# A change to a kernel

A Trainium2 kernel in Tile. Each change is traced through the code before it is run; then its result is given, and at the end why.

## The inputs

From the reference program:

~~~python
D_MODEL = 1024
BATCH = 1
SEQ = 256
DEPTH = 2
EPS = 1e-6
CHUNK = 128
RET_HEADS = 4
RET_DK = 256
RET_DV = 512
RET_QK = RET_HEADS * RET_DK
RET_V = RET_HEADS * RET_DV
ROPE_BASE = 10000.0
SSD_INNER = 2 * D_MODEL
SSD_HEADDIM = 64
SSD_HEADS = SSD_INNER // SSD_HEADDIM
SSD_GROUPS = 4
SSD_HPG = SSD_HEADS // SSD_GROUPS
SSD_STATE = 128
SSD_CONV = 4
SSD_BC = SSD_GROUPS * SSD_STATE
SSD_CONV_CH = SSD_INNER + 2 * SSD_BC
D_FF = -(-8 * D_MODEL // (3 * 256)) * 256
IN_SIZES = (RET_QK, RET_QK, RET_V, RET_V, SSD_INNER, SSD_CONV_CH, SSD_HEADS, D_MODEL, D_MODEL)
D_IN = sum(IN_SIZES)
kernel_name = "hybrid_retention_ssd_gated_block"
_drawn_inputs = setup_inputs
def setup_inputs(seed: int = 0) -> dict:
    key = jax.random.key(seed)
    ks = jax.random.split(key, 20)
    f32 = jnp.float32
    def nrm(k, shape, fan_in):
        return jax.random.normal(k, shape, f32) * (fan_in ** -0.5)
    def gain(k, shape):
        return 1.0 + 0.02 * jax.random.normal(k, shape, f32)
    dt0 = jnp.exp(jax.random.uniform(ks[6], (DEPTH, SSD_HEADS), f32, math.log(1e-3), math.log(1e-1)))
    dt_bias = dt0 + jnp.log(-jnp.expm1(-dt0))
    a_log = jnp.log(jax.random.uniform(ks[7], (DEPTH, SSD_HEADS), f32, 1.0, 16.0))
    return {
        "x": jax.random.normal(ks[0], (BATCH, SEQ, D_MODEL), f32),
        "norm_mix_w": gain(ks[1], (DEPTH, D_MODEL)),
        "w_in": nrm(ks[2], (DEPTH, D_MODEL, D_IN), D_MODEL),
        "ret_out": nrm(ks[3], (DEPTH, RET_V, D_MODEL), RET_V),
        "conv_w": nrm(ks[4], (DEPTH, SSD_CONV, SSD_CONV_CH), SSD_CONV),
        "conv_b": 0.02 * jax.random.normal(ks[5], (DEPTH, SSD_CONV_CH), f32),
        "dt_bias": dt_bias,
        "a_log": a_log,
        "d_skip": gain(ks[8], (DEPTH, SSD_HEADS)),
        "ssd_norm_w": gain(ks[9], (DEPTH, SSD_INNER)),
        "ssd_out": nrm(ks[10], (DEPTH, SSD_INNER, D_MODEL), SSD_INNER),
        "w_o": nrm(ks[11], (DEPTH, D_MODEL, D_MODEL), D_MODEL),
        "norm_ffn_w": gain(ks[12], (DEPTH, D_MODEL)),
        "w_gate_up": nrm(ks[13], (DEPTH, D_MODEL, 2 * D_FF), D_MODEL),
        "w_down": nrm(ks[14], (DEPTH, D_FF, D_MODEL), D_FF),
        "final_norm_w": gain(ks[15], (D_MODEL,)),
    }
def setup_inputs(seed=0):
    import zlib
    import numpy as np
    out = dict(_drawn_inputs(seed))
    spreads = {}
    factors = {'conv_b': 2.757,
     'd_skip': 6.259,
     'ssd_norm_w': 3.775,
     'norm_ffn_w': 2.963,
     'final_norm_w': 2.86}
    for name, (base, spread) in spreads.items():
        noise = np.random.default_rng([zlib.crc32(name.encode()), seed]).standard_normal(out[name].shape)
        drawn = base * np.exp(spread * noise) if base else spread * noise
        out[name] = __import__('jax').numpy.asarray(drawn.astype(out[name].dtype))
    for name, factor in factors.items():
        out[name] = (out[name] * factor).astype(out[name].dtype)
    return out
~~~

## The kernel

This version passes the check below. Parts that the changes do not touch are left out, as marked.

~~~python
import math
from contextlib import ExitStack
from heapq import heappop, heappush
import concourse.bass as bass
import concourse.tile as tile
from concourse import mybir
from concourse._compat import with_exitstack
F32 = mybir.dt.float32
F32R = mybir.dt.float32r
AF = mybir.ActivationFunctionType
ALU = mybir.AluOpType
PSUM = bass.MemoryType.PSUM
DRAM = bass.MemoryType.DRAM
P = 128
D = 1024
SEQ = 256
NT = 2
DEPTH = 2
EPS = 1e-6
RH, DK, DV = 4, 256, 512
SG, HPG, HD = 4, 8, 64
NH = SG * HPG
M2 = NT * NH
FF = 2816
NPAIR = FF // 512
C_Q, C_K, C_V, C_G, C_Z, C_X, C_DT, C_GR, C_GS = 0, 1024, 2048, 4096, 6144, 8192, 11264, 11296, 12320
NB = 24
K_ID, K_GT, K_LE, K_COS, K_SIN, K_DEC = 0, 128, 256, 640, 896, 1152
K_N = K_DEC + RH * SEQ
class Op:
    def __init__(self, eng, cost, fn, pr, table=None):
        self.eng, self.cost, self.fn, self.pr, self.table = eng, cost, fn, pr, table
class Event:
    def __init__(self):
        self.src, self.waiters, self.value = None, [], None
class Sem:
    def __init__(self, n):
        self.free, self.waiters = [(0.0, None)] * n, []
class Stream:
    def __init__(self, gen):
        self.gen, self.value, self.eng, self.after = gen, None, None, []
class Flow:
    TABLE = 1283.0
    HOP = {
        "pe": {"pe": 0.0, "act": 197.0, "dve": 197.0, "pool": 197.0, "sp": 100.0},
        "act": {"pe": 271.0, "act": 153.0, "dve": 142.0, "pool": 170.0, "sp": 100.0},
        "dve": {"pe": 256.0, "act": 128.0, "dve": 127.0, "pool": 155.0, "sp": 100.0},
        "pool": {"pe": 200.0, "act": 75.0, "dve": 74.0, "pool": 75.0, "sp": 100.0},
        "sp": {"pe": 0.0, "act": 0.0, "dve": 0.0, "pool": 0.0, "sp": 0.0},
    }
    def __init__(self):
        self.now, self.seq, self.live = 0.0, 0, 0
        self.events, self.ready = [], {}
        self.busy, self.table, self.cur = set(), None, None
        self.dma_free = 0.0
    def _push(self, t, what, arg):
        self.seq += 1
        heappush(self.events, (t, self.seq, what, arg))
    def _mark(self):
        return (self.now, self.cur.eng if self.cur else None)
    def spawn(self, gen):
        self.live += 1
        p = Stream(gen)
        if self.cur:
            p.eng = self.cur.eng
            p.after = [self._mark()]
        self._push(self.now, "go", p)
    def transfer(self, nbytes):
        start = max(self.now + 650.0, self.dma_free)
        self.dma_free = start + nbytes / 360.0
        return self.dma_free + 1200.0 - self.now
    def set(self, ev, value=None):
        ev.src, ev.value = self._mark(), value
        for p in ev.waiters:
            p.value = value
            p.after.append(ev.src)
            self._push(self.now, "go", p)
        ev.waiters = []
    def release(self, sem):
        if sem.waiters:
            p = sem.waiters.pop(0)
            p.after.append(self._mark())
            self._push(self.now, "go", p)
        else:
            sem.free.append(self._mark())
    def _step(self, p):
# ... lines 87 to 94 left out
        self.cur = None
        if isinstance(req, Op):
            t = max([self.now] + [a + self.HOP[e][req.eng] for a, e in p.after if e])
            p.after = []
            self._push(t, "ready", (req, p))
        elif isinstance(req, Event):
            if req.src:
                p.value = req.value
                p.after.append(req.src)
                self._push(self.now, "go", p)
            else:
                req.waiters.append(p)
        elif isinstance(req, Sem):
            if req.free:
                p.after.append(req.free.pop(0))
                self._push(self.now, "go", p)
            else:
                req.waiters.append(p)
        else:
            p.after = []
            self._push(self.now + req, "go", p)
    def run(self):
        while self.events:
            self.now = self.events[0][0]
            while self.events and self.events[0][0] <= self.now:
# ... lines 120 to 122 left out
                elif what == "ready":
                    self.ready.setdefault(arg[0].eng, []).append((seq, *arg))
                else:
                    self.busy.discard(arg)
            for eng, ops in self.ready.items():
                if not ops or eng in self.busy:
                    continue
                best = min(ops, key=lambda o: (o[1].pr + self._loads(o[1]), o[0]))
                ops.remove(best)
                _, op, p = best
# ... lines 133 to 137 left out
                p.after.append((self.now + cost, eng))
                self.busy.add(eng)
                self._push(self.now + cost, "free", eng)
                self._push(self.now + cost, "go", p)
        assert not self.live, f"{self.live} streams never ended"
    def _loads(self, op):
        return float(op.table is not None and self.table is not None and op.table != self.table)
TABLES = {AF.Exp: "exp", AF.Silu: "silu", AF.Sigmoid: "sigmoid"}
# ... lines 146 to 150 left out
    ssd_out, w_o, norm_ffn_w, w_gate_up, w_down, final_norm_w, consts, out,
):
    nc = tc.nc
    HB, RB, TAIL, WARM = 6, 4, 5, 2
    cp = ctx.enter_context(tc.tile_pool(name="cp", bufs=1))
    wp = ctx.enter_context(tc.tile_pool(name="wp", bufs=HB))
    big = ctx.enter_context(tc.tile_pool(name="big", bufs=4))
    tp = ctx.enter_context(tc.tile_pool(name="tp", bufs=2))
    sp = ctx.enter_context(tc.tile_pool(name="sp", bufs=2))
    accp = ctx.enter_context(tc.tile_pool(name="accp", bufs=4, space=PSUM))
    trp = ctx.enter_context(tc.tile_pool(name="trp", bufs=2, space=PSUM))
    smp = ctx.enter_context(tc.tile_pool(name="smp", bufs=2, space=PSUM))
    drp = ctx.enter_context(tc.tile_pool(name="drp", bufs=2, space=DRAM))
    fl = Flow()
    def act(n, pr, out, in_, func, psum=False, **kw):
        ptr = sum(hasattr(kw.get(a), "shape") for a in ("scale", "bias"))
        cost = 0.833 * n + (50 if psum else 92) + 93 * ptr + (95 if "accum_out" in kw else 0)
        return Op("act", cost, lambda: nc.scalar.activation(out=out, in_=in_, func=func, **kw),
                  pr, TABLES.get(func))
    def dve(n, pr, fn):
        return Op("dve", 1.04 * n + 69, fn, pr)
    def tt(n, pr, out, in0, in1, op):
        return dve(n, pr, lambda: nc.vector.tensor_tensor(out=out, in0=in0, in1=in1, op=op))
    def stt(n, pr, out, in0, scalar, in1, op0, op1):
        return Op("dve", 1.04 * n + 130, lambda: nc.vector.scalar_tensor_tensor(
            out=out, in0=in0, scalar=scalar, in1=in1, op0=op0, op1=op1), pr)
    def ts(n, pr, out, in0, s1, s2, op0, op1=None):
        kw = {} if op1 is None else {"op1": op1}
        return Op("dve", 0.52 * n + 70, lambda: nc.vector.tensor_scalar(
            out=out, in0=in0, scalar1=s1, scalar2=s2, op0=op0, **kw), pr)
    def pool(n, pr, out, in0, in1, op):
        cost = 470 if op == ALU.pow else 2.09 * n + 155
        return Op("pool", cost, lambda: nc.gpsimd.tensor_tensor(out=out, in0=in0, in1=in1, op=op), pr)
    def pe(cost, pr, fn):
        return Op("pe", cost, fn, pr)
    def mm_cost(n, fp32=False):
        return max(n * (4 if fp32 else 1) / 2.4 + 2.5, 109)
    def pooled(pool_, shape, dt, tag, bufs):
        sem = Sem(bufs)
        return sem, lambda name=tag: pool_.tile(list(shape), dt, tag=tag, name=name, bufs=bufs)
    accS, new_acc = pooled(accp, (P, 512), F32, "acc", 4)
    trS, new_tr = pooled(trp, (P, 512), F32, "tr", 2)
    smS, new_sm = pooled(smp, (P, 512), F32, "sm", 2)
    rawS, new_raw = pooled(wp, (P, D), F32, "raw", RB)
    hlS = Sem(HB)
    caS, new_ca = pooled(tp, (P, 2, SEQ), F32, "ca", 2)
    cbS, new_cb = pooled(tp, (P, 2, SEQ), F32, "cb", 2)
    silS, new_sil = pooled(tp, (P, 512), F32, "sil", 3)
    sxS, new_sx = pooled(tp, (P, 512), F32, "sx", 4)
    segS, new_seg = pooled(tp, (P, HPG, P), F32, "seg", 2)
    wbS, new_wb = pooled(tp, (P, D), F32, "wb", 1)
    prS, cbmS = Sem(1), Sem(2)
    bigS = {k: Sem(4) for k in ("A", "C", "D", "Y", "xT")}
    def new_big(tag, dt, shape=(P, 4, SEQ)):
        return big.tile(list(shape), dt, tag=tag, name=tag)
    h = [cp.tile([P, D], F32, tag=f"h{t}", name=f"h{t}") for t in range(NT)]
    cst = cp.tile([P, K_N], F32, tag="cst", name="cst")
    ident = cst[:, K_ID : K_ID + P]
    gt = cst[:, K_GT : K_GT + P]
    le = cst[:, K_LE : K_LE + P]
    ones = cst[:, K_LE + P : K_LE + 2 * P]
    cos = cst[:, K_COS : K_COS + SEQ]
    sin = cst[:, K_SIN : K_SIN + SEQ]
    mhalf = cp.tile([P, 2], F32, tag="mhalf", name="mhalf")
    jobs = []
    specs = []
    def add_job(srcs):
        evs = []
        for src, k, n in srcs:
            ev = Event()
            evs.append(ev)
            specs.append((src, k, n, ev, len(jobs)))
        jobs.append(evs)
    def rows(w, k0, k, n0, n):
        return (w[k0 : k0 + k * P, n0 : n0 + n].rearrange("(k p) n -> p k n", p=P), k, n)
    def tm_srcs(w, n0, n=512, kper=2):
        return [rows(w, k0, kper, n0, n) for k0 in range(0, D, kper * P)]
    def fm_srcs(w, n0):
        return [rows(w, k0, 4, n0, 256) for k0 in range(0, D, 4 * P)]
    def out_srcs(w):
        return [rows(w, k0, 1, 0, D) for k0 in range(0, w.shape[0], P)]
    first_pieces, rest_pieces = Event(), Event()
    def feeder():
        for i, (src, k, n, ev, job) in enumerate(specs):
            if i == 4:
                fl.set(first_pieces)
                yield rest_pieces
            yield rawS
            def load():
                raw = new_raw()
                nc.sync.dma_start(out=raw[:, : k * n].rearrange("p (k n) -> p k n", k=k), in_=src)
                return raw
            raw = yield Op("sp", 450, load, job)
            fl.spawn(splitter(raw, k, n, ev, job, fl.transfer(512 * k * n)))
    def splitter(raw, k, n, ev, job, landed):
        yield landed
        yield hlS
        m = k * n
        pr = job - 0.7
        def split_h():
            wh = wp.tile([P, D], F32R, tag="wh", name="wh")
            nc.scalar.activation(out=wh[:, :m], in_=raw[:, :m], func=AF.Copy)
            return wh
        wh = yield Op("act", 0.833 * m + 92, split_h, pr)
        def split_l():
            wl = wp.tile([P, D], F32R, tag="wl", name="wl")
            nc.vector.tensor_tensor(out=wl[:, :m], in0=raw[:, :m], in1=wh[:, :m].bitcast(F32), op=ALU.subtract)
            return wl
        wl = yield Op("dve", 1.04 * m + 69, split_l, pr)
        fl.release(rawS)
        fl.set(ev, (wh[:, :m].rearrange("p (k n) -> p k n", k=k), wl[:, :m].rearrange("p (k n) -> p k n", k=k)))
    def mm3(ps, lh, ll, rh, rl, first, last):
        nc.tensor.matmul(ps, lhsT=lh, rhs=rh, start=first, stop=False)
        nc.tensor.matmul(ps, lhsT=lh, rhs=rl, start=False, stop=False)
        nc.tensor.matmul(ps, lhsT=ll, rhs=rh, start=False, stop=last)
    class Operand:
        def __init__(self, n, tags):
            self.n, self.tags = n, tags
            self.parts = [None] * n
            self.ready = [[Event() for _ in range(NT)] for _ in range(n)]
        def take(self, i):
            tag = self.tags[i]
            if self.parts[i] is None:
                self.parts[i] = Event()
                yield bigS[tag]
                yield bigS[tag]
                fl.set(self.parts[i], (new_big(tag, F32R), new_big(tag, F32R)))
            else:
                yield self.parts[i]
        def at(self, i):
            return self.parts[i].value
        def drop(self, i):
            fl.release(bigS[self.tags[i]])
            fl.release(bigS[self.tags[i]])
    def transposed(src, n, dst, i, t, pr):
        yield from dst.take(i)
        yield trS
        def emit():
            ps = new_tr()
            for j in range(n):
                nc.tensor.transpose(out=ps[:, j * P : (j + 1) * P], in_=src[:, j * P : (j + 1) * P], identity=ident)
            return ps[:, : n * P].rearrange("p (j t) -> p j t", j=n)
        v = yield pe(110 * n, pr, emit)
        dh, dl = (a[:, :n, t * P : (t + 1) * P] for a in dst.at(i))
        yield act(n * P, pr, dh, v, AF.Copy, psum=True)
        yield tt(n * P, pr, dl, v, dh.bitcast(F32), ALU.subtract)
        fl.release(trS)
        fl.set(dst.ready[i][t])
    def power(ms, n, pr, tag, bufs):
        r = sp.tile([P, 2], F32, tag=tag, name=tag, bufs=bufs)
        yield pool(n, pr, r[:, :n], ms[:, :n], mhalf[:, :n], ALU.pow)
        return r
    def small2(tag, bufs=6):
        return sp.tile([P, 2], F32, tag=tag, name=tag, bufs=bufs)
    def load_wb(src, pr):
        yield wbS
        def emit():
            w = new_wb()
            nc.gpsimd.dma_start(out=w, in_=src.partition_broadcast(P))
            return w
        w = yield Op("pool", 1050, emit, pr)
        yield 4000.0
        return w
    class Norm:
        def __init__(self, w):
            self.xT = Operand(2, ["xT", "xT"])
            self.w, self.wb, self.left = w, [Event(), Event()], 4
            self.rstd = [Event() for _ in range(NT)]
            self.ss = [None, None]
        def start(self, pr):
            wb = yield from load_wb(self.w, pr)
            for e in self.wb:
                fl.set(e, wb)
        def half(self, t, n, pr):
            nsl = slice(n * 512, (n + 1) * 512)
            fl.spawn(self.square(t, n, pr))
            wb = yield self.wb[n]
            yield silS
            xn = new_sil()
            yield tt(512, pr, xn, h[t][:, nsl], wb[:, nsl], ALU.mult)
            self.left -= 1
            if not self.left:
                fl.release(wbS)
            yield from transposed(xn, 4, self.xT, n, t, pr)
            fl.release(silS)
        def square(self, t, n, pr):
# ... lines 337 to 341 left out
            junk = new_sil()
            yield act(512, pr + (0.5 if pr < 0 else 0.05), junk, h[t][:, nsl], AF.Square, scale=1.0 / 32.0, accum_out=ss[:, n : n + 1])
            fl.release(silS)
            if n == 0:
# ... lines 346 to 348 left out
            ms = small2("ms")
            yield ts(1, pr, ms[:, :1], ss[:, 0:1], ss[:, 1:2], EPS, ALU.add, ALU.add)
            r = yield from power(ms, 1, pr, "rstd", 6)
            fl.set(self.rstd[t], r[:, :1])
    at_job = [0]
    def tm_job(xT, post, n=512, kper=2, token_outer=False):
# ... lines 355 to 358 left out
        if not token_outer:
            order.sort(key=lambda tk: tk[1])
        acc = [None] * NT
        for t, k in order:
# ... lines 363 to 367 left out
            def emit():
                if k == 0:
                    acc[t] = new_acc()
                xh, xl = xT.at(k // 4)
                mm3(acc[t][:, :n], xh[:, k % 4, tsl], xl[:, k % 4, tsl], wh[:, k % kper, :], wl[:, k % kper, :], k == 0, k == 7)
# ... lines 373 to 375 left out
            if k == 7:
                fl.spawn(post(t, acc[t], j))
    def fm_job(xT, post):
        j = at_job[0]
# ... lines 380 to 382 left out
        ps = None
        for b in range(2):
            fsl = slice(b * P, (b + 1) * P)
            for k in range(8):
# ... lines 387 to 389 left out
                def emit():
                    a = new_acc() if ps is None else ps
                    xh, xl = xT.at(k // 4)
                    mm3(a[:, b * SEQ : (b + 1) * SEQ], wh[:, k % 4, fsl], wl[:, k % 4, fsl],
                        xh[:, k % 4, :], xl[:, k % 4, :], k == 0, k == 7)
                    return a
                ps = yield pe(3 * mm_cost(256), j + 0.5, emit)
                if b == 1 and k % 4 == 3:
                    fl.release(hlS)
        fl.spawn(post(ps, j))
    def out_job(op, nk, post, head=0):
        j = at_job[0]
# ... lines 402 to 409 left out
            def emit():
                if acc[t][n] is None:
                    acc[t][n] = new_acc()
                gh, gl = op.at(k // 4)
                tsl = slice(t * P, (t + 1) * P)
                nsl = slice(n * 512, (n + 1) * 512)
                mm3(acc[t][n], gh[:, k % 4, tsl], gl[:, k % 4, tsl], wh[:, 0, nsl], wl[:, 0, nsl], k == 0, k == nk - 1)
# ... lines 417 to 430 left out
        for t in range(NT):
            for n in range(2):
                for k in range(nk - TAIL, nk):
                    yield from part(t, n, k)
                    if t == 1 and n == 1:
                        fl.release(hlS)
                        if k % 4 == 3 or k == nk - 1:
                            op.drop(k // 4)
                fl.spawn(post(t, n, acc[t][n], j))
    def add_layer_jobs(l):
        for c in range(4):
            add_job(tm_srcs(w_in[l], C_V + 512 * c, kper=1 if l == c == 0 else 2))
        for c in range(3):
            add_job(tm_srcs(w_in[l], C_DT + 352 * c, 352))
# ... lines 445 to 464 left out
    def params(l, done):
        cvr = sp.tile([P, P], F32, tag="cvr", name="cvr", bufs=1)
        prm = sp.tile([P, 3, NH], F32, tag="prm", name="prm", bufs=1)
        def emit():
            nc.gpsimd.dma_start(out=cvr[0:96, :], in_=conv_w[l].rearrange("i (b c) -> (i b) c", c=P))
            nc.gpsimd.dma_start(out=cvr[96:120, :], in_=conv_b[l].rearrange("(b c) -> b c", c=P))
            for i, s in enumerate((dt_bias, a_log, d_skip)):
                nc.gpsimd.dma_start(out=prm[:, i, :], in_=s[l].partition_broadcast(P))
        yield 9000.0
        yield Op("pool", 5200, emit, 0)
        yield 3000.0
        yield smS
        def tr():
            ps = new_sm()
            nc.tensor.transpose(out=ps[:, :120], in_=cvr[:120, :], identity=ident[:120, :120])
            return ps
        ps = yield pe(110, 0, tr)
        cv = sp.tile([P, 5, NB], F32, tag="cv", name="cv", bufs=1)
        yield dve(120, 0, lambda: nc.vector.tensor_copy(out=cv.rearrange("p i b -> p (i b)"), in_=ps[:, :120]))
        fl.release(smS)
        fl.set(done, (cv, prm))
    def layer(l, mix, nxt):
        xT = mix.xT
        par = Event()
        fl.spawn(params(l, par))
        v_ev = [[Event() for _ in range(NT)] for _ in range(RH)]
        v_t = [None] * RH
        def v_post(c):
            def post(t, ps, j):
                if t == 0:
                    v_t[c] = Event()
                    yield bigS["A"]
                    yield bigS["Y"]
                    fl.set(v_t[c], (new_big("A", F32R, (P, NT, DV)), new_big("Y", F32R, (P, NT, DV))))
                vh, vl = yield v_t[c]
                r = yield mix.rstd[t]
                yield act(512, j, vh[:, t, :], ps, AF.Identity, psum=True, scale=r)
                yield stt(512, j, vl[:, t, :], ps, r, vh[:, t, :].bitcast(F32), ALU.mult, ALU.subtract)
                fl.release(accS)
                fl.set(v_ev[c][t])
            return post
        for c in range(RH):
            first = l == c == 0
            yield from tm_job(xT, v_post(c), kper=1 if first else 2, token_outer=l > 0 and c == 0)
        rr_ev = Event()
        def token_rows():
# ... lines 511 to 514 left out
            dg = tp.tile([P, P], F32, tag="ca", name="dg", bufs=2)
            for t in range(NT):
                r = yield mix.rstd[t]
                yield ts(P, pr, dg, ident, r, None, ALU.mult)
                def emit():
                    if not box:
                        box.append(new_sm())
                    nc.tensor.matmul(box[0][:, t * P : (t + 1) * P], lhsT=ones, rhs=dg, start=True, stop=True)
                yield pe(mm_cost(P, True), pr, emit)
            fl.release(caS)
            rr = tp.tile([P, 3, SEQ], F32, tag="rr", name="rr", bufs=1)
            ps = box[0][:, :SEQ]
            yield dve(256, pr, lambda: nc.vector.tensor_copy(out=rr[:, 0, :], in_=ps))
            yield tt(256, pr, rr[:, 1, :], cos, ps, ALU.mult)
            yield tt(256, pr, rr[:, 2, :], sin, ps, ALU.mult)
            fl.release(smS)
            fl.set(rr_ev, rr)
        fl.spawn(token_rows())
        dps = sp.tile([P, M2], F32, tag="dps", name="dps", bufs=1)
        dt_ev = [Event() for _ in range(NT)]
        sgr, sgr_ev = [None] * NT, [[Event() for _ in range(3)] for _ in range(NT)]
        def gr_post(c):
            def post(t, ps, j):
                r = yield mix.rstd[t]
                lo = NH if c == 0 else 0
                if lo:
                    _, prm = yield par
                    yield stt(NH, j, dps[:, t * NH : (t + 1) * NH], ps[:, :NH], r, prm[:, 0, :], ALU.mult, ALU.add)
                    fl.set(dt_ev[t])
                    yield bigS["D"]
                    sgr[t] = new_big("D", F32, (P, D))
                o = 352 * c + lo - NH
                yield act(352 - lo, j, sgr[t][:, o : o + 352 - lo], ps[:, lo:352], AF.Sigmoid, psum=True, scale=r)
                fl.release(accS)
                fl.set(sgr_ev[t][c])
            return post
        steps_ev = Event()
        def small(tag):
            return sp.tile([P, M2], F32, tag=tag, name=tag, bufs=1)
        def v3(a):
            return a.rearrange("p (t h) -> p t h", t=NT)
        def steps():
            pr = at_job[0] + 1
            _, prm = yield par
            ea = sp.tile([P, NH], F32, tag="ea", name="ea", bufs=1)
            yield dt_ev[0]
            yield dt_ev[1]
            ax, sr, pol, dtt, la = small("ax"), small("sr"), small("pol"), small("dtt"), small("la")
            n = M2
            yield stt(n, pr, ax, dps, -1.0, dps, ALU.mult, ALU.max)
            yield act(n, pr, ax, ax, AF.Exp, scale=-1.0)
            yield act(NH, pr, ea, prm[:, 1, :], AF.Exp)
            yield ts(n, pr, sr, ax, 2.0, None, ALU.add)
            yield dve(6 * n, pr, lambda: nc.vector.reciprocal(out=sr, in_=sr))
            yield tt(n, pr, sr, ax, sr, ALU.mult)
            yield tt(n, pr, ax, sr, sr, ALU.mult)
            cf = [2.0 / (2 * i + 1) for i in range(9)]
            yield ts(n, pr, pol, ax, cf[8], cf[7], ALU.mult, ALU.add)
            for i in range(6, -1, -1):
                yield tt(n, pr, pol, pol, ax, ALU.mult)
                yield ts(n, pr, pol, pol, cf[i], None, ALU.add)
            yield tt(n, pr, pol, pol, sr, ALU.mult)
            yield stt(n, pr, dtt, dps, 0.0, pol, ALU.max, ALU.add)
            yield stt(n, pr, v3(la), v3(dtt), -1.0, ea.unsqueeze(1).broadcast_to([P, NT, NH]), ALU.mult, ALU.mult)
            yield 1200.0
            yield smS
            def sums():
                ps = new_sm()
                nc.tensor.matmul(ps[:, :M2], lhsT=le, rhs=la, start=True, stop=True)
                nc.tensor.matmul(ps[:, M2 : M2 + NH], lhsT=gt, rhs=la[:, :NH], start=True, stop=True)
                return ps
            ps = yield pe(240, pr, sums)
            acs, dec = small("acs"), small("dec")
            yield dve(n, pr, lambda: nc.vector.tensor_copy(out=acs, in_=ps[:, :M2]))
            yield act(n, pr, dec, ps[:, NH : M2 + NH], AF.Exp, psum=True)
            fl.release(smS)
            yield smS
            def sums_t():
                ps = new_sm()
                for t in range(NT):
                    nc.tensor.matmul(ps[:NH, t * P : (t + 1) * P], lhsT=la[:, t * NH : (t + 1) * NH], rhs=le,
                                     start=True, stop=True)
                return ps
            ps = yield pe(430, pr, sums_t)
            acsT = sp.tile([NH, NT, P], F32, tag="acsT", name="acsT", bufs=1)
            yield act(SEQ, pr, acsT, ps[:NH, :SEQ].rearrange("p (t i) -> p t i", t=NT), AF.Copy, psum=True)
            fl.release(smS)
            def out_dma():
                dr = drp.tile([NT, NH, P], F32, tag="acs", name="acs")
                nc.sync.dma_start(out=dr.rearrange("t h i -> h t i"), in_=acsT)
                return dr
            dr = yield Op("sp", 100, out_dma, pr)
            yield 2500.0
            fl.set(steps_ev, (dtt, acs, dec, dr))
        for c in range(3):
            if c == 1:
                fl.spawn(steps())
            yield from tm_job(xT, gr_post(c), 352)
        ret_ev = [Event() for _ in range(RH)]
        def rotary(dst, done):
            def post(ps, j):
                rr = yield rr_ev
                pv = ps.rearrange("p (b t) -> p b t", b=2)
                d = yield dst
                yield caS
                yield cbS
                tcx, tsx = new_ca(), new_cb()
                yield tt(512, j, tcx, pv, rr[:, 1, :].unsqueeze(1).broadcast_to([P, 2, SEQ]), ALU.mult)
                yield tt(512, j, tsx, pv, rr[:, 2, :].unsqueeze(1).broadcast_to([P, 2, SEQ]), ALU.mult)
                fl.release(accS)
                yield pool(SEQ, j, d[:, 0, :], tcx[:, 0, :], tsx[:, 1, :], ALU.subtract)
                yield pool(SEQ, j, d[:, 1, :], tsx[:, 0, :], tcx[:, 1, :], ALU.add)
                fl.release(caS)
                fl.release(cbS)
                fl.set(done)
            return post
        def retention(hd, dst, q_ev, k_ev):
            pr = at_job[0]
            yield q_ev
            yield k_ev
            q, k = dst.value[:, 0:2, :], dst.value[:, 2:4, :]
            yield smS
            def scores():
                ps = new_sm()
                for b in range(2):
                    nc.tensor.matmul(ps[:, :SEQ], lhsT=k[:, b, :P], rhs=q[:, b, :], start=b == 0, stop=b == 1)
                for b in range(2):
                    nc.tensor.matmul(ps[:, SEQ : SEQ + P], lhsT=k[:, b, P:], rhs=q[:, b, P:], start=b == 0, stop=b == 1)
                return ps
            ps = yield pe(1290, pr, scores)
            fl.release(bigS["C"])
            yield prS
            yield caS
            yield cbS
            prb = tp.tile([P, 3 * P], F32, tag="pr", name="pr", bufs=1)
            ph = tp.tile([P, 3 * P], F32R, tag="ca", name="ph", bufs=2)
            pl = tp.tile([P, 3 * P], F32R, tag="cb", name="pl", bufs=2)
            dec = cst[:, K_DEC + hd * SEQ : K_DEC + (hd + 1) * SEQ]
            yield tt(SEQ, pr, prb[:, :SEQ], ps[:, :SEQ], dec, ALU.mult)
            yield tt(P, pr, prb[:, SEQ:], ps[:, SEQ : SEQ + P], dec[:, :P], ALU.mult)
            fl.release(smS)
            yield act(3 * P, pr, ph, prb, AF.Copy)
            yield tt(3 * P, pr, pl, prb, ph.bitcast(F32), ALU.subtract)
            for t in range(NT):
                yield v_ev[hd][t]
            vh, vl = v_t[hd].value
            yield smS
            yield smS
            def mix0():
                y = new_sm("y0")
                mm3(y, ph[:, :P], pl[:, :P], vh[:, 0, :], vl[:, 0, :], True, True)
                return y
            def mix1():
                y = new_sm("y1")
                mm3(y, ph[:, P : 2 * P], pl[:, P : 2 * P], vh[:, 0, :], vl[:, 0, :], True, False)
                mm3(y, ph[:, 2 * P :], pl[:, 2 * P :], vh[:, 1, :], vl[:, 1, :], False, True)
                return y
# ... lines 672 to 680 left out
            for t, y in enumerate((y0, y1)):
                yield act(512, pr, yt[:, t, :], y, AF.Square, psum=True, accum_out=ss[:, t : t + 1])
                yield act(512, pr, yt[:, t, :], y, AF.Copy, psum=True)
                fl.release(smS)
            ms = small2("ms")
            yield ts(2, pr, ms, ss, 1.0 / DV, EPS, ALU.mult, ALU.add)
            r = yield from power(ms, 2, pr, "rr2", 6)
            fl.set(ret_ev[hd], (yt, r))
        for hd in range(RH):
            dst, q_ev, k_ev = Event(), Event(), Event()
            def slot(dst):
                yield bigS["C"]
                fl.set(dst, new_big("C", F32))
            fl.spawn(slot(dst))
            yield from fm_job(xT, rotary_half(rotary, dst, 0, q_ev))
            yield from fm_job(xT, rotary_half(rotary, dst, 1, k_ev))
            fl.spawn(retention(hd, dst, q_ev, k_ev))
        def conv(ps, blk, dst, pr):
            cv, _ = yield par
# ... lines 700 to 703 left out
            u, cvt = new_ca(), new_cb()
            yield tt(512, pr, u, pv, rr[:, 0, :].unsqueeze(1).broadcast_to([P, 2, SEQ]), ALU.mult)
            fl.release(accS)
            def col(i, b):
                return cv[:, i, blk + b : blk + b + 1]
            def first():
                for b in range(2):
                    nc.scalar.activation(out=cvt[:, b, :], in_=u[:, b, :], func=AF.Identity, scale=col(3, b), bias=col(4, b))
            def tap(s):
                for b in range(2):
                    nc.vector.scalar_tensor_tensor(out=cvt[:, b, s:], in0=u[:, b, : SEQ - s], scalar=col(3 - s, b),
                                                   in1=cvt[:, b, s:], op0=ALU.mult, op1=ALU.add)
            yield Op("act", 980, first, pr)
            for s in range(1, 4):
                yield Op("dve", 790, lambda: tap(s), pr)
            yield act(512, pr, dst, cvt, AF.Silu)
            fl.release(caS)
            fl.release(cbS)
        bc = [Event(), Event()]
        bc_ev = [[Event(), Event()] for _ in range(2)]
        def bc_post(w, jj):
            def post(ps, j):
                if jj == 0:
                    yield bigS["D"]
                    fl.set(bc[w], new_big("D", F32))
                d = yield bc[w]
                yield from conv(ps, 16 + 4 * w + 2 * jj, d[:, 2 * jj : 2 * jj + 2, :], j)
                fl.set(bc_ev[w][jj])
            return post
        for w in range(2):
            for jj in range(2):
                yield from fm_job(xT, bc_post(w, jj))
        xs_t = [Event() for _ in range(SG)]
        xs_ev = [[Event(), Event()] for _ in range(SG)]
        ys_ev = [Event() for _ in range(SG)]
        cb_left = [SG]
        def xs_post(g, jj):
            def post(ps, j):
                if jj == 0:
                    yield bigS["C"]
                    fl.set(xs_t[g], new_big("C", F32, (P, NT, 512)))
                xs = yield xs_t[g]
                yield sxS
                sT = new_sx("sT").rearrange("p (b t) -> p b t", b=2)
                yield from conv(ps, 4 * g + 2 * jj, sT, j)
                yield trS
                def emit():
                    tps = new_tr()
                    for t in range(NT):
                        for b in range(2):
                            nc.tensor.transpose(out=tps[:, (2 * t + b) * P : (2 * t + b + 1) * P],
                                                in_=sT[:, b, t * P : (t + 1) * P], identity=ident)
                    return tps
                tps = yield pe(440, j, emit)
                yield act(512, j, xs[:, :, jj * 256 : (jj + 1) * 256], tps.rearrange("p (t c) -> p t c", t=NT),
                          AF.Copy, psum=True)
                fl.release(sxS)
                fl.release(trS)
                fl.set(xs_ev[g][jj])
            return post
        def hb(col, o, g):
            return col[:, o + g * HPG : o + (g + 1) * HPG].unsqueeze(2).broadcast_to([P, HPG, HD])
        def h3(a):
            return a.rearrange("p (h d) -> p h d", d=HD)
        def ssd_group(g):
            pr = at_job[0]
            lp = j_g + g
            dtt, acs, dec, dr = yield steps_ev
            _, prm = yield par
            for w in range(2):
                yield bc_ev[w][g // 2]
            bT, cT = bc[0].value, bc[1].value
            yield cbmS
            yield smS
            def scores():
                ps = new_sm("cps")
                nc.tensor.matmul(ps[:, :SEQ], lhsT=bT[:, g, :P], rhs=cT[:, g, :], start=True, stop=True)
                nc.tensor.matmul(ps[:, SEQ : SEQ + P], lhsT=bT[:, g, P:], rhs=cT[:, g, P:], start=True, stop=True)
                return ps
            ps = yield pe(650, pr, scores)
            cb = sp.tile([P, 3, P], F32, tag="cbm", name="cbm")
            yield tt(3 * P, lp, cb, ps[:, : 3 * P].rearrange("p (b i) -> p b i", b=3),
                     cst[:, K_LE : K_LE + 3 * P].rearrange("p (b i) -> p b i", b=3), ALU.mult)
            fl.release(smS)
            cb_left[0] -= 1
            if not cb_left[0]:
                fl.release(bigS["D"])
                fl.release(bigS["D"])
            for e in xs_ev[g]:
                yield e
            xs = xs_t[g].value
            x0_ev = Event()
            for t in range(NT):
                fl.spawn(ssd_chunk(g, t, lp, pr, dtt, acs, dec, dr, prm, cb, xs, x0_ev))
        def ssd_chunk(g, t, lp, pr, dtt, acs, dec, dr, prm, cb, xs, x0_ev):
            yield segS
            def bring():
                sg = new_seg()
                nc.sync.dma_start(out=sg, in_=dr[t, g * HPG : (g + 1) * HPG, :].partition_broadcast(P))
                return sg
            sg = yield Op("sp", 1500, bring, lp)
            yield 2500.0
            c0 = t * NH + g * HPG
            yield Op("pool", 1860, lambda: nc.gpsimd.tensor_tensor(
                out=sg, in0=sg, in1=acs[:, c0 : c0 + HPG].unsqueeze(2).broadcast_to([P, HPG, P]), op=ALU.subtract), lp)
            yield Op("pool", 2730, lambda: nc.gpsimd.tensor_scalar(
                out=sg, in0=sg, scalar1=0.0, scalar2=None, op0=ALU.min), lp)
            yield act(1024, lp, sg, sg, AF.Exp)
            yield tt(1024, lp, sg, sg, cb[:, 2 * t, :].unsqueeze(1).broadcast_to([P, HPG, P]), ALU.mult)
            yield sxS
            xdt = new_sx("xdt")
            yield tt(512, lp, h3(xdt), h3(xs[:, t, :]), hb(dtt, t * NH, g), ALU.mult)
            yield sxS
            tail = new_sx("tail")
            dsb = prm[:, 2, g * HPG : (g + 1) * HPG].unsqueeze(2).broadcast_to([P, HPG, HD])
            yield pool(512, lp, h3(tail), h3(xs[:, t, :]), dsb, ALU.mult)
            if t == 1:
                x0 = yield x0_ev
                yield smS
                def inter():
                    ps = new_sm("ips")
                    nc.tensor.matmul(ps, lhsT=cb[:, 1, :], rhs=x0, start=True, stop=True)
                    return ps
                ips = yield pe(856, pr, inter)
                yield tt(512, lp, h3(x0), h3(ips), hb(dec, 0, g), ALU.mult)
                fl.release(smS)
                yield pool(512, lp, tail, tail, x0, ALU.add)
                fl.release(sxS)
            yield smS
            def intra():
                ps = new_sm("yps")
                for i in range(HPG):
                    nc.tensor.matmul(ps[:, i * HD : (i + 1) * HD], lhsT=sg[:, i, :], rhs=xdt[:, i * HD : (i + 1) * HD],
                                     start=True, stop=True)
                return ps
            yps = yield pe(870, pr, intra)
            fl.release(segS)
            yield tt(512, lp, xs[:, t, :], yps, tail, ALU.add)
            fl.release(smS)
            fl.release(sxS)
            if t == 0:
                yield tt(512, lp, h3(xdt), h3(xdt), hb(dec, NH, g), ALU.mult)
                fl.set(x0_ev, xdt)
            else:
                fl.release(sxS)
                fl.release(cbmS)
                fl.set(ys_ev[g])
        j_g = at_job[0] + 2 * SG
        for g in range(SG):
            for jj in range(2):
                yield from fm_job(xT, xs_post(g, jj))
            fl.spawn(ssd_group(g))
        yr = Operand(RH, ["Y", "Y", "A", "A"])
        def g_post(hd):
            def post(t, ps, j):
                r = yield mix.rstd[t]
                yield silS
                sil = new_sil()
                yield act(512, j, sil, ps, AF.Silu, psum=True, scale=r)
                fl.release(accS)
                yt, rs = yield ret_ev[hd]
                yield stt(512, j, sil, yt[:, t, :], rs[:, t : t + 1], sil, ALU.mult, ALU.mult)
                if t == 1:
                    fl.release(bigS["A"])
                yield from transposed(sil, 4, yr, hd, t, j)
                fl.release(silS)
# ... lines 870 to 873 left out
        def ret_post(t, n, ps, j):
            nsl = slice(n * 512, (n + 1) * 512)
            for e in sgr_ev[t]:
                yield e
            yield tt(512, j, sgr[t][:, nsl], ps, sgr[t][:, nsl], ALU.mult)
            fl.release(accS)
            fl.set(mr_ev[t][n])
# ... lines 881 to 884 left out
        def ssd_w(i):
            w = yield from load_wb(ssd_norm_w[l][i * D : (i + 1) * D], at_job[0])
            fl.set(wbs[i], w)
        for i in range(2):
            fl.spawn(ssd_w(i))
        def z_post(g):
            def post(t, ps, j):
                r = yield mix.rstd[t]
                yield silS
                sil = new_sil()
                yield act(512, j, sil, ps, AF.Silu, psum=True, scale=r)
                fl.release(accS)
                yield ys_ev[g]
                y = xs_t[g].value[:, t, :]
                yield tt(512, j, sil, sil, y, ALU.mult)
                ss, ms = small2("ss"), small2("ms")
                yield act(512, j, y, sil, AF.Square, accum_out=ss[:, :1])
                if t == 1:
                    fl.release(bigS["C"])
                yield ts(1, j, ms[:, :1], ss[:, :1], 1.0 / 512, EPS, ALU.mult, ALU.add)
                rz = yield from power(ms, 1, j, "rz", 6)
                w = yield wbs[g // 2]
# ... lines 907 to 916 left out
        def gs_post(c):
            def post(t, ps, j):
                r = yield mix.rstd[t]
                if c == 0:
                    yield bigS["D"]
                    sgs[t] = new_big("D", F32, (P, D))
                yield act(512, j, sgs[t][:, c * 512 : (c + 1) * 512], ps, AF.Sigmoid, psum=True, scale=r)
                fl.release(accS)
                fl.set(sgs_ev[t][c])
            return post
# ... lines 927 to 931 left out
        ffn = Norm(norm_ffn_w[l])
        fl.spawn(ffn.start(at_job[0]))
        def ssd_post(t, n, ps, j):
            nsl = slice(n * 512, (n + 1) * 512)
            yield sgs_ev[t][n]
            yield tt(512, j - 1, sgs[t][:, nsl], ps, sgs[t][:, nsl], ALU.mult)
            fl.release(accS)
            yield mr_ev[t][n]
            yield tt(512, j - 1, sgr[t][:, nsl], sgr[t][:, nsl], sgs[t][:, nsl], ALU.add)
            yield from transposed(sgr[t][:, nsl], 4, mT, n, t, j - 1)
            if n == 1:
                fl.release(bigS["D"])
                fl.release(bigS["D"])
        yield from out_job(yz, 16, ssd_post)
        def add_to(norm):
            def post(t, n, ps, j):
                nsl = slice(n * 512, (n + 1) * 512)
                yield tt(512, j - 1, h[t][:, nsl], h[t][:, nsl], ps, ALU.add)
                fl.release(accS)
                yield from norm.half(t, n, j - 1)
            return post
        yield from out_job(mT, 8, add_to(ffn), head=8 - TAIL)
        gu = Operand(NPAIR + 1, ["A", "C", "Y", "A", "C", "Y"])
        for c in range(NPAIR + 1):
            n = 512 if c < NPAIR else FF - 512 * NPAIR
            kper = 2 if c < NPAIR else 4
            sg_ev = [Event() for _ in range(NT)]
            def gate_post(n, sg_ev):
                def post(t, ps, j):
                    r = yield ffn.rstd[t]
                    yield silS
                    s = new_sil()
                    yield act(n, j, s[:, :n], ps[:, :n], AF.Silu, psum=True, scale=r)
                    fl.release(accS)
                    fl.set(sg_ev[t], s)
                return post
            def up_post(n, sg_ev, c):
                def post(t, ps, j):
                    s = yield sg_ev[t]
                    r = yield ffn.rstd[t]
                    yield stt(n, j, s[:, :n], ps[:, :n], r, s[:, :n], ALU.mult, ALU.mult)
                    fl.release(accS)
                    yield from transposed(s, n // P, gu, c, t, j)
                    fl.release(silS)
                return post
            yield from tm_job(ffn.xT, gate_post(n, sg_ev), n, kper, token_outer=c == 0)
            yield from tm_job(ffn.xT, up_post(n, sg_ev, c), n, kper)
        for i in range(2):
            ffn.xT.drop(i)
        fl.spawn(nxt.start(at_job[0]))
        yield from out_job(gu, FF // P, add_to(nxt))
    def rotary_half(rotary, dst, which, done):
        part = Event()
        def give():
            d = yield dst
            fl.set(part, d[:, 2 * which : 2 * which + 2, :])
        fl.spawn(give())
        return rotary(part, done)
    class Final(Norm):
        def half(self, t, n, pr):
            nsl = slice(n * 512, (n + 1) * 512)
            fl.spawn(self.square(t, n, pr))
            wb = yield self.wb[n]
            yield silS
            hw = new_sil()
            yield tt(512, pr, hw, h[t][:, nsl], wb[:, nsl], ALU.mult)
            r = yield self.rstd[t]
            if n == 0:
                yield ts(512, pr, hw, hw, r, None, ALU.mult)
            else:
                yield act(512, pr, hw, hw, AF.Identity, scale=r)
            yield Op("sp", 100, lambda: nc.sync.dma_start(out=out[0, t * P : (t + 1) * P, nsl], in_=hw), pr)
            fl.release(silS)
    for l in range(DEPTH):
        add_layer_jobs(l)
    def whole():
# ... lines 1008 to 1010 left out
        junk = cp.tile([P, 2], F32, tag="junk", name="junk")
        def fills():
            nc.vector.memset(mhalf, -0.5)
            nc.vector.memset(zeros, 0.0)
        def load(dst, src):
            return Op("sp", 450, lambda: nc.sync.dma_start(out=dst, in_=src), -1)
        def x_half(t, n):
            nsl = slice(n * 512, (n + 1) * 512)
            yield load(h[t][:, nsl], x[0, t * P : (t + 1) * P, nsl])
            fl.spawn(arrived(t, n, fl.transfer(4 * P * 512)))
        def arrived(t, n, ns):
            yield ns
            yield from norms[0].half(t, n, -1)
        def warm():
            yield Op("act", 1400, lambda: nc.scalar.activation(out=junk, in_=mhalf, func=AF.Copy), -2)
        def warm_pe():
            yield smS
            def emit():
                ps = new_sm("idle")
                for _ in range(WARM):
                    nc.tensor.matmul(ps, lhsT=zeros[:, :P], rhs=zeros, start=True, stop=True)
            yield pe(WARM * 1700, -2, emit)
            fl.release(smS)
            fl.release(sxS)
        def w_half(n):
            nsl = slice(n * 512, (n + 1) * 512)
            yield load(first_wb[:, nsl], norm_mix_w[0][nsl].partition_broadcast(P))
            fl.spawn(w_arrived(n, fl.transfer(4 * P * 512)))
        def w_arrived(n, ns):
            yield ns
            fl.set(norms[0].wb[n], first_wb)
# ... lines 1042 to 1060 left out
    def rest_of_consts():
        yield 9000.0
        yield Op("sp", 450, lambda: nc.sync.dma_start(out=cst[:, K_ID + P :], in_=consts[:, K_ID + P :]), -1)
# ... lines 1064 to 1087 left out
_INS = ["x", "norm_mix_w", "w_in", "ret_out", "conv_w", "conv_b", "dt_bias", "a_log", "d_skip", "ssd_norm_w",
        "ssd_out", "w_o", "norm_ffn_w", "w_gate_up", "w_down", "final_norm_w"]
def kernel(**inputs):
# ... lines 1091 to 1097 left out
    for name in _INS:
        a = _np.ascontiguousarray(inputs[name])
        arrays[f"in_{name}_dram"] = a
        args.append(nc.dram_tensor(f"in_{name}_dram", a.shape, _mybir.dt.from_np(a.dtype), kind="ExternalInput").ap())
    a = _constants(_np)
    arrays["consts_dram"] = a
    args.append(nc.dram_tensor("consts_dram", a.shape, _mybir.dt.from_np(a.dtype), kind="ExternalInput").ap())
    args.append(nc.dram_tensor("out_0_dram", (1, SEQ, D), F32, kind="ExternalOutput").ap())
# ... lines 1106 to 1110 left out
~~~

## The check

Each version is built for the chip and then run in the instruction-level simulator with its race detector on. The run must end, and the outputs must be finite and agree with the reference within bounds. A version can fail by a data race, a semaphore race, a deadlock, NaN or inf, wrong values, a read of memory that it has not written, or a refusal by the build. The simulator fills memory that was never written with NaN and refuses most reads of bytes that still belong to an earlier tile. Tile gives a tile its slot at its first write; tiles of one tag take their slots in the order in which the code first writes them, while other ready work may be reordered; a deadlock over slots is found when the kernel is built.

## Change 1, to the kernel above

~~~diff
--- before.py
+++ after.py
@@ -184,7 +184,7 @@
     def pe(cost, pr, fn):
         return Op("pe", cost, fn, pr)
     def mm_cost(n, fp32=False):
-        return max(n * (4 if fp32 else 1) / 2.4 + 2.5, 109)
+        return n * 4 / 2.4 + 4 if fp32 else max(n / 2.4 + 13.4, 110)
     def pooled(pool_, shape, dt, tag, bufs):
         sem = Sem(bufs)
         return sem, lambda name=tag: pool_.tile(list(shape), dt, tag=tag, name=name, bufs=bufs)
@@ -584,8 +584,8 @@
                 nc.tensor.matmul(ps[:, M2 : M2 + NH], lhsT=gt, rhs=la[:, :NH], start=True, stop=True)
                 return ps
             ps = yield pe(240, pr, sums)
-            acs, dec = small("acs"), small("dec")
-            yield dve(n, pr, lambda: nc.vector.tensor_copy(out=acs, in_=ps[:, :M2]))
+            nacs, dec = small("nacs"), small("dec")
+            yield ts(n, pr, nacs, ps[:, :M2], -1.0, None, ALU.mult)
             yield act(n, pr, dec, ps[:, NH : M2 + NH], AF.Exp, psum=True)
             fl.release(smS)
             yield smS
@@ -605,7 +605,7 @@
                 return dr
             dr = yield Op("sp", 100, out_dma, pr)
             yield 2500.0
-            fl.set(steps_ev, (dtt, acs, dec, dr))
+            fl.set(steps_ev, (dtt, nacs, dec, dr))
         for c in range(3):
             if c == 1:
                 fl.spawn(steps())
@@ -622,8 +622,8 @@
                 yield tt(512, j, tcx, pv, rr[:, 1, :].unsqueeze(1).broadcast_to([P, 2, SEQ]), ALU.mult)
                 yield tt(512, j, tsx, pv, rr[:, 2, :].unsqueeze(1).broadcast_to([P, 2, SEQ]), ALU.mult)
                 fl.release(accS)
-                yield pool(SEQ, j, d[:, 0, :], tcx[:, 0, :], tsx[:, 1, :], ALU.subtract)
-                yield pool(SEQ, j, d[:, 1, :], tsx[:, 0, :], tcx[:, 1, :], ALU.add)
+                yield tt(SEQ, j, d[:, 0, :], tcx[:, 0, :], tsx[:, 1, :], ALU.subtract)
+                yield tt(SEQ, j, d[:, 1, :], tsx[:, 0, :], tcx[:, 1, :], ALU.add)
                 fl.release(caS)
                 fl.release(cbS)
                 fl.set(done)
@@ -768,7 +768,7 @@
         def ssd_group(g):
             pr = at_job[0]
             lp = j_g + g
-            dtt, acs, dec, dr = yield steps_ev
+            dtt, nacs, dec, dr = yield steps_ev
             _, prm = yield par
             for w in range(2):
                 yield bc_ev[w][g // 2]
@@ -794,8 +794,8 @@
             xs = xs_t[g].value
             x0_ev = Event()
             for t in range(NT):
-                fl.spawn(ssd_chunk(g, t, lp, pr, dtt, acs, dec, dr, prm, cb, xs, x0_ev))
-        def ssd_chunk(g, t, lp, pr, dtt, acs, dec, dr, prm, cb, xs, x0_ev):
+                fl.spawn(ssd_chunk(g, t, lp, pr, dtt, nacs, dec, dr, prm, cb, xs, x0_ev))
+        def ssd_chunk(g, t, lp, pr, dtt, nacs, dec, dr, prm, cb, xs, x0_ev):
             yield segS
             def bring():
                 sg = new_seg()
@@ -804,19 +804,20 @@
             sg = yield Op("sp", 1500, bring, lp)
             yield 2500.0
             c0 = t * NH + g * HPG
-            yield Op("pool", 1860, lambda: nc.gpsimd.tensor_tensor(
-                out=sg, in0=sg, in1=acs[:, c0 : c0 + HPG].unsqueeze(2).broadcast_to([P, HPG, P]), op=ALU.subtract), lp)
-            yield Op("pool", 2730, lambda: nc.gpsimd.tensor_scalar(
-                out=sg, in0=sg, scalar1=0.0, scalar2=None, op0=ALU.min), lp)
-            yield act(1024, lp, sg, sg, AF.Exp)
-            yield tt(1024, lp, sg, sg, cb[:, 2 * t, :].unsqueeze(1).broadcast_to([P, HPG, P]), ALU.mult)
+            def decays():
+                for i in range(HPG):
+                    nc.scalar.activation(out=sg[:, i, :], in_=sg[:, i, :], func=AF.Exp, bias=nacs[:, c0 + i : c0 + i + 1])
+            yield Op("act", HPG * (0.833 * P + 185), decays, lp, "exp")
+            yield Op("dve", 1.04 * 1024 + 130, lambda: nc.vector.scalar_tensor_tensor(
+                out=sg, in0=sg, scalar=3.0e38, in1=cb[:, 2 * t, :].unsqueeze(1).broadcast_to([P, HPG, P]),
+                op0=ALU.min, op1=ALU.mult), lp)
             yield sxS
             xdt = new_sx("xdt")
             yield tt(512, lp, h3(xdt), h3(xs[:, t, :]), hb(dtt, t * NH, g), ALU.mult)
             yield sxS
             tail = new_sx("tail")
             dsb = prm[:, 2, g * HPG : (g + 1) * HPG].unsqueeze(2).broadcast_to([P, HPG, HD])
-            yield pool(512, lp, h3(tail), h3(xs[:, t, :]), dsb, ALU.mult)
+            yield tt(512, lp, h3(tail), h3(xs[:, t, :]), dsb, ALU.mult)
             if t == 1:
                 x0 = yield x0_ev
                 yield smS
@@ -827,7 +828,7 @@
                 ips = yield pe(856, pr, inter)
                 yield tt(512, lp, h3(x0), h3(ips), hb(dec, 0, g), ALU.mult)
                 fl.release(smS)
-                yield pool(512, lp, tail, tail, x0, ALU.add)
+                yield tt(512, lp, tail, tail, x0, ALU.add)
                 fl.release(sxS)
             yield smS
             def intra():
~~~

### Trace

1. The hunks in order:
   - `mm_cost`: the modelled PE cost, read by `Flow` only.
   - `steps`: tile `acs` becomes `nacs` ([P, 64] fp32, `sp`, one buffer), written by `ts(..., ps[:, :M2], -1.0, None, ALU.mult)` in place of a copy.
   - `steps_ev` now carries `nacs`.
   - rotary: two [P, 256] Pool operations move to DVE.
   - `ssd_group` and `ssd_chunk`: renamed arguments.
   - chunk body: the Pool subtract, the Pool min, one Exp and one multiply become eight Exp activations with a bias, plus one `scalar_tensor_tensor`; `tail` moves to DVE.
   - chunk 1: `tail + x0` moves to DVE.

2. `mm_cost(n)`: for n = 256, 512 and 352 the result was 109.2, 215.8 and 149.2. It is now 120.1, 226.7 and 160.1. For fp32 n = 128 it was 215.8 and is now 217.3. No operand uses the value, but the order in which streams emit can move. Can a moved order break data? Every lambda runs when `Flow` picks it, and its predecessors in the stream, its `Event`s and its `Sem`s have been met by then. Tile derives its dependencies from the emitted order. A slower or faster model therefore alters interleaving, not the producers.

3. Could the new interleaving strand a `Sem`? A tight one is `sxS` with 4 slots.
   - Chunk (g, 0) takes xdt and tail and releases tail after `intra`. Its xdt is released by chunk (g, 1) after `x0` is used.
   - Chunk (g, 1) takes xdt and tail and releases both at the end.
   - `segS` has 2 slots, so (0,0) and (0,1) enter first and use at most 4 `sx` slots.
   - (0,0) finishes `intra` and sets `x0_ev`, and (0,1) can then finish.
   - If (1,0) enters on the freed `seg`, it competes for one slot. A request by (0,1) for tail is queued first or served once (1,0) frees its own tail, and `sem.waiters.pop(0)` is FIFO.
   - To strand it, (1,1) would have to take its xdt ahead of a tail request that (0,1) makes one DVE operation after its own xdt. (1,1) gets a `seg` only after the whole of (1,0)'s `intra`.
   - `xs_post` also holds one `sx` through `conv` and a transpose. Parts of `conv` are left out, but its visible releases of ca and cb do not depend on a chunk.

   No stranding appears on a plausible order.

4. `smS`, `caS` and `cbS`: only `retention` takes two `smS`, and `prS` of 1 keeps two retentions from each holding one. The other `smS` holders shown release after operations on engines. Rotary, retention and the visible part of `conv` take ca before cb. Rotary's releases keep their place, after both final operations: `fl.release(caS)`, `fl.release(cbS)`, `fl.set(done)`.

5. Is the `nacs` write legal? `ts` gives `tensor_scalar(out=nacs, in0=ps[:, :64], scalar1=-1.0, scalar2=None, op0=mult)`. It has one PSUM input and an SBUF output. The PSUM page of the Trainium skill (PSUM — Partial Sum Buffer) permits VectorE to read PSUM, with at most one tensor input from it. The matmul `ps[:, :M2]` writes all 64 columns before the read. `dec` still reads columns 32 to 95, written by the two matmuls (0..63 and 64..95). Both reads precede `fl.release(smS)`.

6. Does any reader of `acs` remain? In the printed bodies of `steps`, `ssd_group` and `ssd_chunk`, only `acsT` and the DRAM tag `"acs"` remain, and those are separate objects. `acsT` comes from its own matmul in `sums_t`, unnegated, so `dr` still holds +acs. The unpack `dtt, nacs, dec, dr` matches the four-tuple.

7. Rotary values: `d[:,0] = tcx[:,0] - tsx[:,1]` and `d[:,1] = tsx[:,0] + tcx[:,1]`, the same operands as before. All are SBUF fp32 tiles on 128 partitions starting at partition 0, so no DVE input pair starts in different quadrants.

8. `decays`, first trip i = 0, for t = 0, g = 0: c0 = 0, in place on `sg[:, 0, :]`, bias `nacs[:, 0:1]`. Middle trip, t = 0, g = 2, i = 4: c0 = 16, bias column 20. Last trip, t = 1, g = 3, i = 7: c0 = 32 + 24 = 56, bias column 63, the last of 64. The ScalarE page (ScalarE: Activation LUTs) gives func(scale·in + bias), with a [128,1] pointer operand allowed. With the default scale this is exp(acs_i − acs_j), the old subtraction with the sign moved into `nacs`. `Op("act", cost, decays, lp, "exp")` places "exp" in `table`, and `c0` is local to this generator, so no late binding touches it.

9. The clamp at 0 before Exp is gone. Which entries were affected? `sg[j, h, i]` holds acs_i − acs_j. `la` is negative, so entries with i ≥ j are at most 0 apart from rounding between two matmuls, and exp gives about 1 on the diagonal. Entries with i < j are positive. With a up to 16 and dt0 up to 0.1, a head with dt averaging about 0.15 and a = 12 loses about 1.8 per token, or some 230 over 127 tokens. That exceeds 88.7, so Exp yields +inf in masked entries for several heads.

10. Does that inf travel? The next operation on `sg` is `op0=ALU.min` with 3.0e38, then `op1=ALU.mult` by `cb[:, 2 * t, :]`. min(inf, 3.0e38) = 3.0e38, which lies below the fp32 maximum of about 3.4e38. `cb` is scores times the mask. `_constants` is left out, but `le` serves as the cumulative-sum operand giving acs_i = Σ_j le[j,i]·la_j, so it is 0 for j > i. Block 2 was already the only causal mask for t = 1, because the old clamp gave 1, not 0, there. Finite scores times 0 give 0, and 3.0e38 times 0 is 0. The product reaching `intra` is finite and equal to the old one. No inf·0 occurs.

11. Would an inf held in SBUF between these two instructions be counted as a failure by itself? The stated requirement concerns outputs, while a check on the way is named among the failure kinds. The Trainium skill does not say how an Exp overflow is treated by the simulator. This stays the open risk.

12. The `scalar_tensor_tensor` operands: in0 and out are [P, 8, 128], in1 broadcasts [P, 128] over 8, and both inputs are in SBUF from partition 0. In place with equal patterns keeps element order. For t = 0 it reads block 0 and for t = 1 block 2, as before. `intra` reads `sg` afterwards, on PE, and `segS` is released after `intra`.

13. `tail` and `tail + x0` on DVE: the shapes [P, 8, 64] match between `h3(xs)` and `dsb`. `x0` is written by the preceding DVE multiply, and the RAW dependency is on tile accesses Tile sees. `yield smS` for `inter` and its release are untouched.

14. Weighing: the arithmetic, names, indices, operand rules and waits close. The riskiest new access is the read of overflowed `sg` by the masking operation, closed for values by `op0=ALU.min, op1=ALU.mult` with 3.0e38. What remains is a possible objection to the transient inf, ahead of a slim chance of a stranded `Sem`. The forecast is that the version passes.

Verdict before the run: it passes the check (chance of passing: 77 in 100).

### Result

The version produced NaN or inf.

~~~text
NonfiniteError: dt.float32@seg_2073_set:[[1024, 128], [1, 128]]_acted has 5 nonfinite elements, 0.030517578125%
~~~

## Trying a fix

Steps 9 and 11 found it: 5 nonfinite elements of 128 × 128 are the 0.0305 percent, and the pattern with row step 1024 and count 128 is one `sg[:, i, :]` written by `decays`. The repair must bound the argument before each Exp.

~~~diff
--- before.py
+++ after.py
@@ -805,7 +805,10 @@
             yield 2500.0
             c0 = t * NH + g * HPG
+            yield stt(1024, lp, sg, sg, -1.0, nacs[:, c0 : c0 + HPG].unsqueeze(2).broadcast_to([P, HPG, P]),
+                      ALU.mult, ALU.max)
             def decays():
                 for i in range(HPG):
-                    nc.scalar.activation(out=sg[:, i, :], in_=sg[:, i, :], func=AF.Exp, bias=nacs[:, c0 + i : c0 + i + 1])
+                    nc.scalar.activation(out=sg[:, i, :], in_=sg[:, i, :], func=AF.Exp, scale=-1.0,
+                                         bias=nacs[:, c0 + i : c0 + i + 1])
             yield Op("act", HPG * (0.833 * P + 185), decays, lp, "exp")
             yield Op("dve", 1.04 * 1024 + 130, lambda: nc.vector.scalar_tensor_tensor(
~~~

The new DVE operation stores max(-acs_i, -acs_j). With `scale=-1.0` and bias -acs_j the Exp argument becomes min(acs_i, acs_j) - acs_j, at most 0, so every result is at most 1 and unmasked values stay. The Pool operations remain gone and no tile is added. The extra DVE step shifts the emitted order, so a slot deadlock hidden by the first failure is the remaining risk, judged small. Chance of passing: 90 in 100.

The patched version passed the check.

The run confirms that the overflow is gone and that the emitted order builds and ends without a deadlock; the version was not run on a chip. The first failure could not have hidden a slot deadlock of change 1: such a deadlock is found when the kernel is built, and that version got as far as the simulator. Only the order moved by the added step could have brought one. The patch gives up part of the merging, since DVE takes one more pass over `sg`. `scalar=3.0e38` with `op0=ALU.min` now has nothing to clamp and could go. No run tested the other hunks alone.

## Why change 1 failed

The check lists "NaN or inf" as a failure apart from wrong values, and the message names a `seg` tile, not an output. A non-finite value that an Exp activation writes therefore fails the run, even if the mask removes it later. Before the change, `scalar1=0.0` with `op0=ALU.min` ahead of Exp kept these entries finite.

By the code's arithmetic a chip would likely be unharmed: min(inf, 3.0e38) is finite and the masked `cb` entry makes it 0. This takes the mask to be 0 for i < j, as its use in the code suggests; `_constants` is left out. That was not run.

The trace in hindsight. Step 9 reached the overflow: "Exp yields +inf in masked entries". Step 11 asked whether an inf between two instructions counts, noted that "a check on the way is named among the failure kinds", and still left it an open risk; step 14 ranked it below a pass. The separate entry "NaN or inf", together with the removed `op0=ALU.min` at 0.0, was reason to rank the inf above a pass. Step 10's cancellation argument bears on the output values, not on that check.

Step 9's estimate of 230 rests on an assumed average dt. The message shows just 5 elements over the limit in the slice it names, so it does not confirm a margin that wide.

Step 3 is also wrong that (1,1) gets a `seg` "only after the whole of (1,0)'s `intra`": the `fl.release(segS)` after (0,1)'s `intra` can serve it. By then (0,1) already holds its tail, so the conclusion there is unaffected.

Step 4 is wrong that `prS` keeps two retentions from each holding an `smS`. A retention takes one for `scores` before it reaches `yield prS`, and gives it back only after `prb` is written. While one retention waits for `prS` in that way, another that holds `prS` can get only one of the two `smS` it needs for `mix0` and `mix1`. The runs show only that the orders emitted did not strand them.

To carry over. When a clamp is moved from before an Exp to after it, bound the Exp's argument over every element, masked ones included, because this checker rejects an inf in the activation's own output even if the next instruction removes it.
